# A change to a kernel

A Trainium2 kernel in raw Bass. Each change is traced through the code before it is run; then its result is given, and at the end why.

## The inputs

From the reference program:

~~~python
D_MODEL = 1024
BATCH = 1
SEQ = 256
DEPTH = 2
N_HEADS = 16
HEAD_DIM = D_MODEL // N_HEADS
N_MIXERS = 2
GRID_W = 64
NA_ROWS = 8
NA_COLS = 16
DIL_GROUPS = ((128, 1), (512, 4), (2048, 16))
N_GROUPS = len(DIL_GROUPS)
BAND_BLOCK = 128
D_FF = -(-8 * D_MODEL // (3 * 256)) * 256
RMS_EPS = 1e-6
NEG_INF = -1e30
N_A_LAYERS = (DEPTH + 1) // 2
N_B_LAYERS = DEPTH // 2
MEM_LEN = 256
EPS = 1e-6
N_NORMS = 8
D_FF_2 = 2816
RW_HEADS = 8
RW_HEAD_DIM = 64
RW_WIDTH = RW_HEADS * RW_HEAD_DIM
RW_DECAY_RANK = 64
RW_AAA_RANK = 64
RW_GATE_RANK = 128
RW_LN_EPS = 64e-5
RW_SIZES = (RW_WIDTH, RW_WIDTH, RW_WIDTH, RW_DECAY_RANK, RW_AAA_RANK, RW_GATE_RANK)
RW_IN = 3 * RW_WIDTH + RW_DECAY_RANK + RW_AAA_RANK + RW_GATE_RANK
RT_HEADS = 4
RT_KEY_DIM = 128
RT_VAL_DIM = 128
RT_WIDTH = RT_HEADS * RT_VAL_DIM
RT_CHUNK = 128
RT_ROPE_BASE = 10000.0
RT_SIZES = (RT_HEADS * RT_KEY_DIM, RT_HEADS * RT_KEY_DIM, RT_WIDTH, RT_WIDTH)
RT_IN = 2 * RT_HEADS * RT_KEY_DIM + 2 * RT_WIDTH
def setup_inputs(seed=0):
    out = dict(first_inputs(seed))
    for name, value in second_inputs(seed + 1).items():
        if name != "x":
            out[name + "_2"] = value
    return out
def setup_inputs(seed=0):
    import zlib
    import numpy as np
    out = dict(_drawn_inputs(seed))
    spreads = {}
    factors = {'mem_norm_g_2': 3.376,
     'rw_w2_2': 3.726,
     'rw_a0_2': 3.626,
     'rw_k_k_2': 2.827,
     'rw_ln_g_2': 6.831,
     'rw_ln_b_2': 6.542,
     'rt_gn_g_2': 6.495,
     'rt_gn_b_2': 6.355,
     'dsa_q_norm_g_2': 6.546,
     'dsa_kv_norm_g_2': 8.0,
     'sc_conv_b_2': 55.553}
    for name, (base, spread) in spreads.items():
        noise = np.random.default_rng([zlib.crc32(name.encode()), seed]).standard_normal(out[name].shape)
        drawn = base * np.exp(spread * noise) if base else spread * noise
        out[name] = __import__('jax').numpy.asarray(drawn.astype(out[name].dtype))
    for name, factor in factors.items():
        out[name] = (out[name] * factor).astype(out[name].dtype)
    return out
~~~

## The kernel

This version passes the check below. Parts that the changes do not touch are left out, as marked.

~~~python
from contextlib import ExitStack
import numpy as np
import concourse.bass as bass
from concourse import mybir
P = 128
D = 1024
T = 256
KT = D // P
FF = 2816
FT = FF // P
CHUNK = 2048
HEADS, HD = 16, 64
# ... lines 13 to 24 left out
VECS = [(f"{s}{i}_pre", KT) for s, i in STAGES] + [
# ... lines 26 to 60 left out
def build_program(nc, stages, wstream, xin, xtok, memin, memtok, vecs_d, gains_d, consts_d, rpb, small, out):
    NCH = n_chunks(stages)
    with ExitStack() as ctx:
# ... lines 64 to 70 left out
        NORM = {"sq": 2, "hi": KT, "lo": KT, "mv": 1, "rs": 1, "bc": 1, "rb": 1}
# ... lines 72 to 80 left out
        for s_, (kind_, _) in enumerate(stages):
            shares(f"s{s_}pre", "pre", {**NORM, "x": 4 if s_ else 0, "tr": KT if s_ else 0})
            shares(f"s{s_}", "ffn" if kind_ == "ffn" else "attn", ADDS[kind_])
            if kind_ == "xa":
                shares(f"s{s_}m", "mem", {"ld": 32, "sq": 2, "mv": 1, "rs": 1, "bc": 1, "rb": 1, "hi": KT, "lo": KT})
            shares(f"s{s_}post", "post", {"g": 16, "ob": 3, "sq": 4, "mv": 2, "rs": 2})
        shares("end", "pre", {"x": 4})
        def sg(tag, n):
            return sem(base[tag, n][0] if (tag, n) in base else f"{tag}_{n}")
        def at(tag, n, value):
            return sg(tag, n), value + (base[tag, n][1] if (tag, n) in base else 0)
        xt = sb("xt", [P, 2, D])
        x_at = nc.sbuf_base
        xh = sb("xh", [P, KT, T], F32R)
        xl = sb("xl", [P, KT, T], F32R)
# ... lines 96 to 113 left out
        XM = nc.alloc_sbuf_tensor_at("XM", [P, 2, KT * T], F32, offset=x_at)
# ... lines 115 to 188 left out
        def tile_fm(bank, half, slot, hs=xh, ls=xl, off=0, lofs=0):
            first_of = split_tag.pop() if split_tag else None
            for k in range(KT):
                if first_of:
                    nc.tensor.wait_ge(*at(first_of, "lo", k + 1))
                last = mm3(bank[:, half * T:(half + 1) * T], slot, half * KT + k, hs[:, off + k, :], ls[:, lofs + k, :],
                           k == 0, k == KT - 1)
                if mid_tile and half == 1 and k == KT // 2:
                    mid_tile.pop()()
            return last
        def pair_tm(bank, slot, hs=xh, ls=xl, off=0, lofs=0):
            for t in range(2):
                tt = slice(t * P, (t + 1) * P)
                for k in range(KT):
                    wk = slice(k * T, (k + 1) * T)
                    last = mm3t(bank[:, t * T:(t + 1) * T], whi[:, slot, wk], wlo[:, slot, wk],
                                hs[:, off + k, tt], ls[:, lofs + k, tt], k == 0, k == KT - 1)
                    if mid_tile and t == 1 and k == KT // 2:
# ... lines 207 to 217 left out
            for _ in range(3):
                link(dve, nc.vector.tensor_tensor(tmp, y, y, ALU.mult))
                link(dve, nc.vector.scalar_tensor_tensor(tmp, tmp, -0.5, x, ALU.mult, ALU.mult))
                link(dve, nc.vector.scalar_tensor_tensor(y, tmp, 1.5, y, ALU.add, ALU.mult))
        def act_hi(act, g, gs, it, c):
            if isinstance(g, int) and g + 3 >= NCH:
                return
            act.wait_ge(w_used, g + 1)
            act.wait_ge(w_raw[gs], (it + 2) * 16)
            nc.scalar.activation(whi[:, gs, :], raw[:, gs, :], ACT.Copy).then_inc(w_hi, 1)
        def dve_lo(dve, g, gs):
            if isinstance(g, int) and g + 3 >= NCH:
                return
            dve.wait_ge(w_hi, g + 4)
            nc.vector.tensor_tensor(wlo[:, gs, :], raw[:, gs, :], whi[:, gs, :].bitcast(F32),
                                    ALU.subtract).then_inc(w_lo, 1)
        def half_lo(dve, gs, part):
            v = lambda a: a[:, gs, :].rearrange("p (h x) -> p h x", h=2)[:, :, part * 512:(part + 1) * 512]
            return nc.vector.tensor_tensor(v(wlo), v(raw), v(whi).bitcast(F32), ALU.subtract)
        def first_lo(dve, j):
            dve.wait_ge(w_hi, j + 1)
            nc.vector.tensor_tensor(wlo[:, j, :], raw[:, j, :], whi[:, j, :].bitcast(F32),
                                    ALU.subtract).then_inc(w_lo, 1)
        def out_dve(dve, w, nk, beside=lambda dve, c: None):
            def body(c, g, gs, it, p, ps):
                if isinstance(g, int) and c == nk // 2 - 2 and g + 3 < NCH:
                    dve.wait_ge(w_hi, g + 4)
                    half_lo(dve, gs, 0).then_inc(w_front, 1)
                else:
                    dve_lo(dve, g, gs)
                beside(dve, c)
            chunk_loop(dve, w, nk // 2 - 1, body, peel=1, last=True)
        def act_phase(act, w, n, is_proj=False):
            chunk_loop(act, w, n, lambda c, g, gs, it, p, ps: act_hi(act, g, gs, it, c), is_proj=is_proj)
        END = FS - KT * T
        FX = F0[:, END - KT * T:END].rearrange("p (k t) -> p k t", t=T)
        GB = F0[:, END:END + D]
        JUNK = F0[:, END + D:END + 2 * D].bitcast(mybir.dt.bfloat16)
        def perm_view(a):
            return a.rearrange("p (r l) -> p l r", r=4)
        def natural(a):
            return a.rearrange("p (l r) -> p l r", r=4)
        def x_fm(tag, k):
            if tag == "s0pre":
                return FX[:, k, :]
            return acc[k % 4][:, (k // 4) * T:(k // 4 + 1) * T]
        def turn_pe(pe, t, k):
            return nc.tensor.transpose(acc[k % 4][:, (k // 4) * T + t * P:(k // 4) * T + (t + 1) * P],
                                       xt[:, t, k * P:(k + 1) * P], ident)
        def stats_pool(gp, tag, cols, c0):
            gp.wait_ge(*at(tag, "mv", 1))
            nc.gpsimd.tensor_tensor(cols, ss[:, c0:c0 + 2], power[:, 0:2], ALU.pow).then_inc(sg(tag, "rs"), 1)
        def post_pool(gp, tag):
            for t in range(2):
                gp.wait_ge(*at(tag, "mv", t + 1))
                nc.gpsimd.tensor_tensor(rsc[:, t:t + 1], ss[:, 6 + t:7 + t], power[:, 0:1], ALU.pow)\
                    .then_inc(sg(tag, "rs"), 1)
        def bcast_pe(pe, tag, rs):
            pe.wait_ge(*at(tag, "rs", 1))
            for t in range(2):
                last = nc.tensor.matmul(mb[:, t * P:(t + 1) * P], rs[:, t:t + 1].to_broadcast([P, P]), ident,
                                        start=True, stop=True)
            last.then_inc(sg(tag, "bc"), 1)
        def bcast_dve(dve, tag, dst, perm=False):
            dve.wait_ge(*at(tag, "bc", 1))
            src = mb[:, 0:T]
            nc.vector.tensor_copy(dst if not perm else perm_view(dst), src if not perm else natural(src))\
                .then_inc(sg(tag, "rb"), 1)
            dve.wait_ge(*at(tag, "rb", 1))
        def pre_hi(act, tag, gain, perm, k):
            if tag != "s0pre":
                act.wait_ge(*at(tag, "tr", k + 1))
            src = x_fm(tag, k)
            nc.scalar.activation(xh[:, k, :] if not perm else perm_view(xh[:, k, :]),
                                 src if not perm else natural(src), ACT.Copy,
                                 scale=v(gain, k)).then_inc(sg(tag, "hi"), 1)
        def pre_sq(act, tag):
            if tag != "s0pre":
                act.wait_ge(*at(tag, "x", 4))
            for t in range(2):
# ... lines 298 to 307 stand in the diff
            f = (lambda a: a) if not perm else perm_view
            n = (lambda a: a) if not perm else natural
            nc.vector.scalar_tensor_tensor(f(xl[:, k, :]), n(x_fm(tag, k)), v(gain, k), f(xh[:, k, :].bitcast(F32)),
                                           ALU.mult, ALU.subtract).then_inc(sg(tag, "lo"), 1)
        def pre_mean(dve, tag):
            dve.wait_ge(*at(tag, "sq", 2))
            nc.vector.tensor_scalar(ss[:, 8:10], ss[:, 4:6], 1.0 / D, EPS, ALU.mult, ALU.add)\
                .then_inc(sg(tag, "mv"), 1)
        def out_banks(kind):
            return [pj[0], pj[1], acc[2], acc[3]] if kind in ("na", "dil") else acc
        def post_act(act, w, tag, ob):
            for b in range(4):
                if b < 3:
                    act.wait_ge(*at(tag, "ob", b + 1))
                else:
                    act.wait_ge(w_used, w.g + 1)
                nc.scalar.activation(JUNK[:, b * 512:(b + 1) * 512], ob[b][:, :], ACT.Square, accum_out=ss[:, b:b + 1])\
                    .then_inc(sg(tag, "sq"), 1)
            act_phase(act, w, 1)
        def post_dve(dve, w, tag, half, nxt, ob):
            tmp = [Sb[:, 0, :], Sb[:, 1, :], PTb[:, 0, :], PTb[:, 1, :]]
            def scaled(b):
                dve.wait_ge(*at(tag, "sq", b + 1))
                link(dve, nc.vector.scalar_tensor_tensor(tmp[b], ob[b][:, :], half * D ** 0.5,
                                                         GB[:, (b % 2) * 512:(b % 2 + 1) * 512], ALU.mult, ALU.mult))
            def mean(t):
                dve.wait_ge(*at(tag, "sq", 2 * t + 2))
                nc.vector.scalar_tensor_tensor(ss[:, 6 + t:7 + t], ss[:, 2 * t:2 * t + 1], D * EPS,
                                               ss[:, 2 * t + 1:2 * t + 2], ALU.add, ALU.add)\
                    .then_inc(sg(tag, "mv"), 1)
            def added(t, h):
                dve.wait_ge(*at(tag, "rs", t + 1))
                x = xt[:, t, h * 512:(h + 1) * 512]
                nc.vector.scalar_tensor_tensor(x, tmp[2 * t + h], rsc[:, t:t + 1], x, ALU.mult, ALU.add)\
                    .then_inc(sg(nxt[0], "x"), 1)
            dve.wait_ge(*at(tag, "g", 16))
            scaled(0)
            mean(0)
            scaled(1)
# ... lines 347 to 362 stand in the diff
            w.g += 1
            if nxt[1]:
                for k in range(4, 6):
                    pre_lo(dve, *nxt, k)
                pre_mean(dve, nxt[0])
                for k in range(6, KT):
                    pre_lo(dve, *nxt, k)
                bcast_dve(dve, nxt[0], rP[:, :], nxt[2])
        def keep_busy(pe, n, g=0):
            for _ in range({3: 2, 4: 2, 5: 0}[n]):
                nc.tensor.matmul(mb[:, T:2 * T], ident, cst[:, 0:T], start=True, stop=True)
        def out_pe(pe, w, nk, lo_at, tag, ready, nxt, beside=lambda pe, c: None, fill=keep_busy, kt0=0,
                   ob=acc, early=0, inside=lambda pe, c: None):
            post = tag + "post"
            def last_chunk(g):
                gs, k0 = g % 3, (nk - 2 + kt0) % nk
                pe.wait_ge(w_lo, g + 1)
                pe.wait_ge(*at(tag, ready, nk))
                for b in range(4):
                    t, h = divmod(b, 2)
                    for kk in range(2):
                        wk = slice(kk * D + h * 512, kk * D + (h + 1) * 512)
                        x = mm3t(ob[b][:, :], whi[:, gs, wk], wlo[:, gs, wk], AR[:, k0 + kk, t * P:(t + 1) * P],
                                 AR[:, lo_at + k0 + kk, t * P:(t + 1) * P], False, kk == 1)
                    if b == 3:
                        x.then_inc(w_used, 1)
                    else:
                        x.then_inc(sg(post, "ob"), 1)
                if not nxt:
                    return
                fill(pe, 3, g + 1)
                pe.wait_ge(*at(nxt, "x", 1))
# ... lines 395 to 402 stand in the diff
            def body(c, g, gs, it, p, ps):
                if c == nk // 2 - 1:
                    last_chunk(g)
                    return
                pe.wait_ge(w_lo, g + 1)
                for kk in range(2):
                    pe.wait_ge(*at(tag, ready, c * 2 + kk + 1))
                    for b in range(2 if c < early else 0, 4):
                        t, h = divmod(b, 2)
                        tt = slice(t * P, (t + 1) * P)
                        kt = (2 * c + kk + kt0) % nk
                        wk = slice(kk * D + h * 512, kk * D + (h + 1) * 512)
                        x = mm3t(ob[b][:, :], whi[:, gs, wk], wlo[:, gs, wk], AR[:, kt, tt],
                                 AR[:, lo_at + kt, tt], c == 0 and kk == 0, False)
                    if kk == 0:
                        inside(pe, c)
                x.then_inc(w_used, 1)
                beside(pe, c)
            chunk_loop(pe, w, nk // 2, body, peel=nk // 2)
        def out_act(act, w, s, nk, beside=lambda act, c: None):
            def body(c, g, gs, it, p, ps):
                act_hi(act, g, gs, it, c)
                beside(act, c)
            act.dma_start(GB, gains_d[s, :, :]).then_inc(sg(f"s{s}post", "g"), 16)
            chunk_loop(act, w, nk // 2 - 1, body, peel=1, last=True)
        def proj_pe(pe, w, n, tiles):
            def body(c, g, gs, it, p, ps):
                pe.wait_ge(w_lo, g + 1)
                pe.wait_ge(pj_free, p + 1)
                j = c % 3 if isinstance(c, int) else None
                tiles(c, (gs - w.g) % 3, pj[ps], gs).then_inc(w_used, 1)
                if after_chunk:
                    after_chunk.pop(0)()
            chunk_loop(pe, w, n, body, peel=min(n, len(after_chunk)), is_proj=True)
        fronts = [0]
        def slices_pe(pe, w, n=2, fill=lambda pe, n: None):
            tag = split_tag.pop()
            if n == 2:
                pe.wait_ge(w_lo, w.g + 1)
            fronts[0] += 1
            pe.wait_ge(w_front, fronts[0])
            for c in range(n):
                pe.wait_ge(pj_free, w.p + c + 1)
            for k in range(KT):
                if k == 4:
                    pe.wait_ge(w_lo, w.g + n)
                pe.wait_ge(*at(tag, "hi", k + 1))
                for c in range(n):
                    for half in range(2):
                        o, wk = pj[(w.p + c) % 3][:, half * T:(half + 1) * T], slice((half * KT + k) * P, (half * KT + k + 1) * P)
                        for i, a in enumerate((whi, wlo)):
                            nc.tensor.matmul(o, a[:, (w.g + c) % 3, wk], xh[:, k, :], start=k == 0 and half == 0 and i == 0,
                                             stop=False, skip_group_check=True)
                pe.wait_ge(*at(tag, "lo", k + 1))
                for c in range(n):
                    for half in range(2):
                        o, wk = pj[(w.p + c) % 3][:, half * T:(half + 1) * T], slice((half * KT + k) * P, (half * KT + k + 1) * P)
                        last = nc.tensor.matmul(o, whi[:, (w.g + c) % 3, wk], xl[:, k, :], start=False,
# ... lines 461 to 472 stand in the diff
            w.p += n
            bcast_pe(pe, tag, rsc[:, 2:4])
            pe.wait_ge(*at(tag, "bc", 1))
        def score_bank(u, U, i):
            if U["H"] == 1:
                return acc[u % 2]
            if U["per"] == 2:
                return ((acc[0], acc[1]), (pj[0], pj[1]))[u % 2][i]
            return acc[i]
        def score_tile(u, U):
            return U["S"][u % len(U["S"])]
        def parts(u, U):
            S = score_tile(u, U)
            if "slots" not in U:
                return [(acc[2 + u % 2], S, PTb[:, u % 2, 0:U["nk"]])]
            PT = U["slots"][u % 2]
            return [(acc[2 + a], S[:, a * 512:(a + 1) * 512], PT[:, a * 512:(a + 1) * 512]) for a in range(2)]
        def n_parts(U):
            return 2 if "slots" in U else 1
        def head_of(u, U, a):
            n = U["nk"] // U["H"]
            S = score_tile(u, U)
            return S[:, a * n:(a + 1) * n]
        def idle(bank, n):
            for _ in range(n):
                nc.tensor.matmul(bank[:, 0:T], ident, cst[:, 0:T], start=True, stop=True)
        def attn_pe(pe, tag, units, u0, deep=2, fill=lambda i: None):
            def scores(u, U):
                back = 2 if U["H"] == 1 or U["per"] == 2 else 1
                if u >= back:
                    pe.wait_ge(*at(tag, "sm", u + 1 - back))
                if "ready" in U:
                    pe.wait_ge(pj_free, 3 + U["ready"])
                for i, (lhsT, rhs, c0, n) in enumerate(U["scores"]):
                    b = score_bank(u, U, i % U["H"])
                    last = nc.tensor.matmul(b[:, c0:c0 + n], lhsT, rhs, start=True, stop=True)
                last.then_inc(sg(tag, "s"), 1)
            def transposes(u, U):
                N = n_parts(U)
                if N == 1 and u >= 2:
                    pe.wait_ge(*at(tag, "pts", u - 1))
                idle(parts(u, U)[0][0], U.get("idle", 0))
                pe.wait_ge(*at(tag, "pn", u + 1))
                for b, (bank, S, _) in enumerate(parts(u, U)):
                    if N == 2 and u >= 1:
                        pe.wait_ge(*at(tag, "pts", 2 * u + b - 1))
                    for j in range(U["nk"] // N // P):
                        last = nc.tensor.transpose(bank[:, j * P:(j + 1) * P], S[:, j * P:(j + 1) * P], ident)
                    last.then_inc(sg(tag, "pt"), 1)
            def values(u, U):
                pe.wait_ge(*at(tag, "pts", n_parts(U) * (u + 1)))
                if U["grp"] >= deep:
                    pe.wait_ge(*at(tag, "od", U["per"] * (U["grp"] + 1 - deep)))
                if "vready" in U:
                    pe.wait_ge(pj_free, 3 + U["vready"])
                PT = U["slots"][u % 2] if "slots" in U else PTb[:, u % 2, :]
                for va, c0, o, first, fin in U["pv"]:
                    last = nc.tensor.matmul(o, va, PT[:, c0:c0 + P], start=first, stop=fin)
                last.then_inc(sg(tag, "pv"), 1)
            scores(u0, units[0])
            fill(-1)
            scores(u0 + 1, units[1])
            fill(-2)
            for i, U in enumerate(units):
                if i == 0:
                    idle(parts(u0, U)[0][0], U.get("lead", 0))
                if i + 2 < len(units):
                    scores(u0 + i + 2, units[i + 2])
                transposes(u0 + i, U)
                if i:
                    values(u0 + i - 1, units[i - 1])
                fill(i)
            values(u0 + len(units) - 1, units[-1])
        def attn_dve(dve, tag, units, u0, finish, after=lambda i: None, busy=(), first=lambda: None):
            def softmax_a(u, U):
                dve.wait_ge(*at(tag, "s", u + 1))
                back = len(U["S"])
                if u >= back:
                    dve.wait_ge(*at(tag, "pt", n_parts(U) * (u + 1 - back)))
                H = U["H"]
# ... lines 553 to 570 left out
            for i, U in enumerate(units):
# ... lines 572 to 581 left out
        def attn_act(act, tag, units, u0, finish, after=lambda i: None):
# ... lines 583 to 590 left out
            def copy_pt(u, U):
                for b, (bank, _, PT) in enumerate(parts(u, U)):
# ... lines 593 to 601 left out
            for i, U in enumerate(units):
# ... lines 603 to 618 left out
        def split_out(tag, perm, o_bank):
            def dst(a):
                return a if not perm else a.rearrange("p (l r) -> p r l", r=4)
            def src(a):
                return a if not perm else a.rearrange("p (r l) -> p r l", r=4)
# ... lines 624 to 633 left out
        def ffn(tag, s, nxt):
            sh = FS - KT * T - 5 * T
# ... lines 636 to 639 left out
            def pe_f(pe, w):
# ... lines 641 to 646 left out
                out_pe(pe, w, FT, FT, tag, "lo2", nxt)
# ... lines 648 to 690 left out
        def first_keys(w, mt):
            at_ = [0, 0, 0]
            def fill(pe, n, g=0):
                if at_[0] == 0:
                    at_[1:] = g % 3, w.p % 3
                    pe.wait_ge(w_lo, g + 1)
                    pe.wait_ge(pj_free, w.p + 1)
                    pe.wait_ge(*at(mt, "lo", KT))
                for i in range(at_[0], at_[0] + n):
                    half, k = divmod(i, KT)
                    last = mm3(pj[at_[2]][:, half * T:(half + 1) * T], at_[1], i, mem_hi[:, k, :], mem_lo[:, k, :],
                               k == 0, k == KT - 1)
                at_[0] += n
                if at_[0] == 16:
                    last.then_inc(w_used, 1)
            early_keys[mt] = fill
            return fill
# ... lines 708 to 731 left out
        def mixer(tag, kind, s, nxt):
# ... lines 733 to 766 left out
            def na_units(ps_):
# ... lines 768 to 770 left out
                for hl, t in ((0, 0), (0, 1), (1, 0), (1, 1)):
                    grp, tt, h = 2 * ps_ + hl, slice(t * P, (t + 1) * P), 4 * ps_ + 2 * hl
                    sc = [(QB[rr, hl, tt], KB[rr, hl, :], 0, T) for rr in heads]
                    pv = [(VB[:, hl, j, rr], a * T + j * P, one_bank(grp)[rr, tt], j == 0, j == 1)
                          for j in range(2) for a, rr in enumerate(heads)]
# ... lines 776 to 780 left out
            def dil_units(ps_):
# ... lines 782 to 784 left out
                for hl, t in ((0, 0), (0, 1), (1, 0), (1, 1)):
# ... lines 786 to 789 left out
                    pv = [(VB[:, i, j, rr], a * 512 + n * P, one_bank(grp)[rr, tt], n == 0, n == 3)
                          for n, (i, j) in enumerate(vs) for a, rr in enumerate(heads)]
# ... lines 792 to 796 left out
            def pe_f(pe, w):
# ... lines 798 to 819 left out
                def fill(i):
                    for _ in range(STEPS.get(i, 0)):
                        c, n = divmod(done[0], 16)
                        if n == 0:
                            pe.wait_ge(w_lo, w.g + 1)
                            pe.wait_ge(pj_free, w.p + 1)
                        half, k = divmod(n, KT)
                        o, slot = pj[w.p % 3][:, half * T:(half + 1) * T], w.g % 3
                        if c % 3 == 2:
                            wk, tt = slice(k * T, (k + 1) * T), slice(half * P, (half + 1) * P)
                            last = mm3t(o, whi[:, slot, wk], wlo[:, slot, wk], xh[:, k, tt], xl[:, k, tt],
                                        k == 0, k == KT - 1)
                        else:
                            last = mm3(o, slot, n, xh[:, k, :], xl[:, k, :], k == 0, k == KT - 1)
                        if n == 15:
                            last.then_inc(w_used, 1)
                            w.g += 1
                            w.p += 1
                        done[0] += 1
                    if i >= 10:
                        first_half(i - 10)
                def first_half(kt):
                    c, kk = divmod(kt, 2)
                    gs = (w.g + c) % 3
                    pe.wait_ge(w_lo, w.g + c + 1)
                    pe.wait_ge(*at(tag, "od", kt + 1))
                    for h in range(2):
                        wk = slice(kk * D + h * 512, kk * D + (h + 1) * 512)
                        mm3t(pj[h][:, :], whi[:, gs, wk], wlo[:, gs, wk], AR[:, kt, 0:P], AR[:, 8 + kt, 0:P],
                             kt == 0, False)
                attn_pe(pe, tag, units, 0, deep=1, fill=fill)
                pe.wait_ge(*at(tag, "od", 8))
                out_pe(pe, w, 8, 8, tag, "od", nxt, ob=out_banks(kind), early=3)
# ... lines 853 to 937 left out
        def xattn(tag, kind, s, nxt):
# ... lines 939 to 958 left out
            def pe_f(pe, w):
# ... lines 960 to 996 left out
                def tm(t):
                    for k in range(KT):
                        wk = slice(k * T, (k + 1) * T)
                        last = mm3t(pj[w.p % 3][:, half_of_bank(t)], whi[:, w.g % 3, wk], wlo[:, w.g % 3, wk],
                                    AR[:, 16 + k, tok(t)], AR[:, 24 + k, tok(t)], k == 0, k == KT - 1)
# ... lines 1002 to 1038 left out
                out_pe(pe, w, 4, 8, tag, "od", nxt, behind, inside=between)
# ... lines 1040 to 1134 left out
        def dsa(tag, kind, s, nxt):
# ... lines 1136 to 1171 left out
            def pe_f(pe, w):
# ... lines 1173 to 1268 left out
                out_pe(pe, w, 8, 8, tag, "rdy", nxt, between, first_keys(w, nmt), 4)
            def dve_f(dve, w):
# ... lines 1271 to 1308 left out
                def out_low(k):
                    kt = (k + 4) % 8
                    dve.wait_ge(S("oh"), k + 1 if k < 4 else 8)
                    src = hb[:, kt - 4, :] if kt >= 4 else pj[kt // 2][:, (kt % 2) * T:(kt % 2 + 1) * T]
                    nc.vector.tensor_tensor(AR[:, 8 + kt, :], src, AR[:, kt, :].bitcast(F32), ALU.subtract)\
# ... lines 1314 to 1461 left out
        def rwrt(tag, kind, s, nxt):
# ... lines 1463 to 1527 left out
            def pe_f(pe, w):
# ... lines 1529 to 1537 left out
                def beside(c):
# ... lines 1539 to 1544 left out
                    elif c == 9:
                        pe.wait_ge(Sx("rot"), 4)
                        for h, bank in enumerate((acc[2], acc[3], acc[0], mb)):
# ... lines 1548 to 1619 left out
                for x, src in enumerate((BT, KTt)):
# ... lines 1621 to 1739 left out
                out_pe(pe, w, 8, 8, tag, "rdy", nxt, lambda pe, c: mem_pe(pe, nmt, c), first_keys(w, nmt), 4,
                       inside=turn_y)
            def dve_f(dve, w):
# ... lines 1743 to 1762 left out
                def beside(c):
# ... lines 1764 to 1773 left out
                    elif c == 9:
                        for h, bank in enumerate((acc[2], acc[3], acc[0], mb)):
# ... lines 1776 to 2074 left out
                        .then_inc(Sx("ttc"), 1)
                zb = [acc[2], acc[3], pj[2], mb]
                def turned(lv):
                    for g in range(4):
                        act.wait_ge(Sx("ZTp"), 4 * lv + g + 1)
                        nc.scalar.activation(ZT[g], u4(zb[g]), ACT.Copy).then_inc(Sx("zt"), 1)
                turned(0)
                for lv in range(1, 6):
                    for g in range(4):
                        act.wait_ge(Sx("Qp"), 4 * (lv - 1) + g + 1)
                        nc.scalar.activation(AM[:, 4 * g:4 * g + 4, 3, :], u4(zb[g]), ACT.Copy).then_inc(Sx("Q"), 1)
                    if lv < 5:
                        turned(lv)
                    if lv < 4:
                        act_hi(act, late[lv - 1], late[lv - 1] % 3, late[lv - 1] // 3, 0)
                    if lv == 1:
                        mem_load(act, nmt)
                mem_squares(act, nmt, [a.bitcast(mybir.dt.bfloat16) for a in (PTb[:, 1, :], AMASK)])
                for t in range(2):
                    act.wait_ge(Sx("yc"), t + 1)
                    nc.scalar.activation(W1[:, t, :], YP[:, t, :], ACT.Square).then_inc(Sx("yq"), 1)
                act.dma_start(GB, gains_d[s, :, :]).then_inc(sg(f"s{s}post", "g"), 16)
                mem_high(act, nmt, mem_order[0:4])
                act_phase(act, w, 1)
                def high_y(i):
                    act.wait_ge(Sx("yf"), i + 1)
                    nc.scalar.activation(AR[:, i, :], YF[:, i, :], ACT.Copy).then_inc(Sx("rhi"), 1)
                act.wait_ge(Sx("yt"), 1)
                for i in range(4):
                    nc.scalar.activation(YF[:, i, :], pj[i // 2][:, (i % 2) * T:(i % 2 + 1) * T], ACT.Identity,
                                         scale=v("ln_g", i), bias=v("ln_b", i)).then_inc(Sx("yl"), 1)
                    if i:
                        high_y(i - 1)
                high_y(3)
                act_phase(act, w, 1)
                act.wait_ge(Sx("rdy"), 8)
                mem_high(act, nmt, mem_order[4:8])
                act_phase(act, w, 1)
            def load(act):
                for dst, src in ((DEC.rearrange("p a n -> p (a n)"), c_dram("decay")), (ROC, c_dram("rot_c")),
                                 (ROS, c_dram("rot_s")), (SCANM, c_dram("scan")), (SWP, c_dram("swap"))):
                    act.dma_start(dst, src).then_inc(Sx("ld"), 16)
                act.dma_start(WA2, small[:, SCOL["wa2"][0]:SCOL["wa2"][0] + 512]).then_inc(Sx("ld"), 16)
                act.dma_start(G2, small[:, SCOL["g2"][0]:SCOL["g2"][0] + 512]).then_inc(Sx("ld"), 16)
            def pool_f(gp):
                gp.wait_ge(Sx("rv"), 1)
                nc.gpsimd.tensor_tensor(rt_stat[:, 24:32], rt_stat[:, 16:24], power[:, 0:1].to_broadcast([P, 8]), ALU.pow)\
                    .then_inc(Sx("rr"), 1)
                gp.wait_ge(Sx("km"), 1)
                nc.gpsimd.tensor_tensor(RS16, SS16, power[:, 0:1].to_broadcast([P, 16]), ALU.pow).then_inc(Sx("kr"), 1)
                for t in range(2):
                    gp.wait_ge(Sx("yv"), t + 1)
                    nc.gpsimd.tensor_tensor(rw_stat[:, 32 * t + 24:32 * t + 32], rw_stat[:, 32 * t + 16:32 * t + 24],
                                            power[:, 0:1].to_broadcast([P, RH]), ALU.pow).then_inc(Sx("yr"), 1)
            return pe_f, dve_f, act_f, load, pool_f
        from_stage = {"ffn": lambda tag, k, s, nxt: ffn(tag, s, nxt), "na": mixer, "dil": mixer, "xa": xattn, "dsa": dsa, "rwrt": rwrt}
        plan = []
        for s, (kind, idx) in enumerate(stages):
            fns = from_stage[kind](f"s{s}", kind, s, f"s{s + 1}pre" if s + 1 < len(stages) else None)
            plan.append((s, kind, idx, fns))
        block = ctx.enter_context(nc.Block())
        def half_of(kind, idx):
            return 0.5 if kind == "ffn" and idx >= 2 else 1.0
        @block.sync
        def _(sp):
            sp.dma_start(vecs[:, :], vecs_d).then_inc(sem("in_vecs"), 16)
            sp.dma_start(FX[:, 0:4, :], xin[:, 0:4, :]).then_inc(x_in[0], 16)
            sp.dma_start(raw[:, 0, :], wstream[0, :, :]).then_inc(w_raw[0], 16)
            sp.dma_start(FX[:, 4:8, :], xin[:, 4:8, :]).then_inc(x_in[1], 16)
            sp.dma_start(cst[:, 0:384], consts_d[:, 0:384]).then_inc(sem("in_cst"), 16)
            sp.dma_start(raw[:, 1, :], wstream[1, :, :]).then_inc(w_raw[1], 16)
            sp.dma_start(xt[:, :, :], xtok).then_inc(x_in[2], 16)
            sp.dma_start(raw[:, 2, :], wstream[2, :, :]).then_inc(w_raw[2], 16)
            plan[0][3][3](sp)
            sp.dma_start(cst[:, 384:400], c_dram("slopes")).then_inc(sem("in_slopes"), 16)
            with sp.Fori(1, NCH // 3) as i:
                for j in range(3):
                    sp.wait_ge(w_lo, i * 3 + (j - 2))
                    sp.dma_start(raw[:, j:j + 1, :], wstream[bass.ds(i * 3 + j, 1), :, :].rearrange("a p n -> p a n"))\
                        .then_inc(w_raw[j], 16)
# ... lines 2155 to 2161 stand in the diff
            sp.wait_ge(sem("stored"), 16 * 4)
        @block.scalar
        def _(act):
            w = Walk()
            act.wait_ge(sem("power"), 1)
            nc.scalar.activation(rsc[:, 0:1], power[:, 0:1], ACT.Copy)
            act.wait_ge(sem("in_vecs"), 16)
            for i in range(2):
                act.wait_ge(x_in[i], 16)
                for k in range(4 * i, 4 * i + 4):
                    pre_hi(act, "s0pre", "na0_pre", False, k)
                act.wait_ge(w_raw[i], 16)
                nc.scalar.activation(whi[:, i, :], raw[:, i, :], ACT.Copy).then_inc(w_hi, 1)
            act.wait_ge(x_in[2], 16)
            pre_sq(act, "s0pre")
            act.wait_ge(w_raw[2], 16)
            nc.scalar.activation(whi[:, 2, :], raw[:, 2, :], ACT.Copy).then_inc(w_hi, 1)
            for s, kind, idx, fns in plan:
                fns[2](act, w)
                post_act(act, w, f"s{s}post", out_banks(kind))
                if s + 1 < len(plan):
                    nx = plan[s + 1]
                    pre_act(act, f"s{s + 1}pre", f"{nx[1]}{nx[2]}_pre", nx[1] == "dil")
                    if len(nx[3]) > 3:
                        nx[3][3](act)
        @block.vector
        def _(dve):
            w = Walk()
            nc.vector.memset(nt[:, :], 0.0).then_inc(pj_free, 3)
            dve.wait_ge(pj_free, 3)
            dve.wait_ge(sem("in_vecs"), 16)
            for i in range(2):
                dve.wait_ge(x_in[i], 16)
                for k in range(4 * i, 4 * i + 4):
                    pre_lo(dve, "s0pre", "na0_pre", False, k)
                first_lo(dve, i)
            pre_mean(dve, "s0pre")
            first_lo(dve, 2)
            bcast_dve(dve, "s0pre", rP[:, :])
            for s, kind, idx, fns in plan:
                fns[1](dve, w)
                if s + 1 < len(plan):
                    nx = plan[s + 1]
                    nxt = (f"s{s + 1}pre", f"{nx[1]}{nx[2]}_pre", nx[1] == "dil")
                else:
                    nxt = ("end", None, False)
                post_dve(dve, w, f"s{s}post", half_of(kind, idx), nxt, out_banks(kind))
        @block.gpsimd
        def _(gp):
            nc.gpsimd.memset(power[:, :], -0.5).then_inc(sem("power"), 1)
            gp.wait_ge(sem("power"), 1)
            stats_pool(gp, "s0pre", rsc[:, 2:4], 8)
            for s, kind, idx, fns in plan:
                if kind == "dsa":
                    gp.wait_ge(sem(f"s{s}_mv"), 1)
                    nc.gpsimd.tensor_tensor(nt[:, 8:12], nt[:, 0:4], power[:, 0:4], ALU.pow)\
                        .then_inc(sem(f"s{s}_rs"), 1)
                if kind == "rwrt":
                    fns[4](gp)
                if kind in ("dsa", "rwrt"):
                    mem_pool(gp, f"s{s + 1}m")
                post_pool(gp, f"s{s}post")
                if s + 1 < len(plan):
                    stats_pool(gp, f"s{s + 1}pre", rsc[:, 2:4], 8)
        @block.tensor
        def _(pe):
            w = Walk()
            pe.wait_ge(sem("in_cst"), 16)
            split_tag.append("s0pre")
            after_chunk.append(lambda: bcast_pe(pe, "s0pre", rsc[:, 2:4]))
            for s, kind, idx, fns in plan:
                fns[0](pe, w)
                if s + 1 < len(plan):
                    split_tag.append(f"s{s + 1}pre")
def extra_tiles(kind, idx, w):
    if kind == "xa":
        q, k = ([fm_tile(w[n][idx], h * P) for h in range(4)] for n in ("xa_wq_2", "xa_wk_2"))
        vt = [tm_tiles(w["xa_wv_2"][idx], h * P, (h + 1) * P) for h in (0, 2)]
        return k[:2] + q[:2] + vt[0] + q[2:] + k[2:] + vt[1]
    if kind == "rwrt":
# ... lines 2242 to 2251 left out
def fm_tile(W, c):
    return W[:, c:c + P].reshape(KT, P, P).transpose(1, 0, 2).reshape(P, KT * P)
def tm_tiles(W, c0, c1):
    a = np.concatenate([W[:, c0:c0 + P], W[:, c1:c1 + P]], axis=1)
    a = a.reshape(KT, P, 2 * P).transpose(1, 0, 2).reshape(P, KT * 2 * P)
    return [a[:, :KT * P], a[:, KT * P:]]
# ... lines 2258 to 2283 left out
def host_arrays(stages, w):
# ... lines 2285 to 2308 left out
    gains.update(mem_g=w["mem_norm_g_2"], mu=w["rw_mu_2"][0], w0=w["rw_w0_2"][0], a0=w["rw_a0_2"][0],
                 k_k=w["rw_k_k_2"][0], k_a=w["rw_k_a_2"][0], r_k=w["rw_r_k_2"][0], ln_g=w["rw_ln_g_2"][0],
                 ln_b=w["rw_ln_b_2"][0], gn_g=w["rt_gn_g_2"][0], gn_b=w["rt_gn_b_2"][0],
                 qn=w["dsa_q_norm_g_2"][0], kvn=w["dsa_kv_norm_g_2"][0], cw0=w["sc_conv_w_2"][0, 0],
                 cw1=w["sc_conv_w_2"][0, 1], cw2=w["sc_conv_w_2"][0, 2], cb=w["sc_conv_b_2"][0])
    vec = np.concatenate([cols(gains[n]) for n, _ in VECS], axis=1)
    fm = lambda a: np.ascontiguousarray(a.T.reshape(KT, P, T).transpose(1, 0, 2))
# ... lines 2316 to 2326 left out
    at = 63 - (p % 64)[:, None, None, None, None] + (4 * ps_[:, None, None, None, None, None] + h[:, None, None]) * 465 \
# ... lines 2328 to 2371 left out
        at, n = SCOL[name]
# ... lines 2373 to 2389 left out
~~~

## The check

Each version is built for the chip and then run in the instruction-level simulator with its race detector on. The run must end, and the outputs must be finite and agree with the reference within bounds. A version can fail by a data race, a semaphore race, a deadlock, NaN or inf, wrong values, a read of memory that it has not written, or a refusal by the build. The simulator fills memory that was never written with NaN and refuses most reads of bytes that still belong to an earlier tile.

## Change 1, to the kernel above

~~~diff
--- before.py
+++ after.py
@@ -298,10 +298,10 @@
                 nc.scalar.activation(JUNK[:, t * D:(t + 1) * D], xt[:, t, :], ACT.Square, accum_out=ss[:, 4 + t:5 + t])\
                     .then_inc(sg(tag, "sq"), 1)
         def pre_act(act, tag, gain, perm):
-            for k in range(4):
+            for k in range(6):
                 pre_hi(act, tag, gain, perm, k)
             pre_sq(act, tag)
-            for k in range(4, KT):
+            for k in range(6, KT):
                 pre_hi(act, tag, gain, perm, k)
         def pre_lo(dve, tag, gain, perm, k):
             dve.wait_ge(*at(tag, "hi", k + 1))
@@ -347,16 +347,14 @@
             scaled(2)
             added(0, 0)
             mean(1)
+            added(0, 1)
+            added(1, 0)
             scaled(3)
-            added(1, 0)
             if nxt[1]:
                 pre_lo(dve, *nxt, 0)
-            added(0, 1)
-            if nxt[1]:
-                pre_lo(dve, *nxt, 1)
             added(1, 1)
             if nxt[1]:
-                for k in range(2, 4):
+                for k in range(1, 4):
                     pre_lo(dve, *nxt, k)
                 half_lo(dve, (w.g - 1) % 3, 1).then_inc(w_lo, 1)
             dve_lo(dve, w.g, w.g % 3)
@@ -395,8 +393,12 @@
                 pe.wait_ge(*at(post, "sq", 3))
                 for k in range(3):
                     turn_pe(pe, 0, k)
-                fill(pe, 4)
+                if fill is not keep_busy:
+                    fill(pe, 4)
                 pe.wait_ge(*at(nxt, "x", 2))
+                for k in range(4, 7):
+                    turn_pe(pe, 0, k)
+                pe.wait_ge(*at(nxt, "x", 3))
                 for k in range(3):
                     turn_pe(pe, 1, k).then_inc(sg(nxt, "tr"), 1)
                 fill(pe, 4)
@@ -461,12 +463,13 @@
                                                 stop=k == KT - 1, skip_group_check=True)
                     if k == KT - 1:
                         last.then_inc(w_used, 1)
+                if k == 0:
+                    pe.wait_ge(*at(tag, "x", 4))
+                    turn_pe(pe, 0, 7)
+                    turn_pe(pe, 0, 3)
+                    turn_pe(pe, 1, 3).then_inc(sg(tag, "tr"), 1)
                 if k < 4:
-                    if k == 1:
-                        pe.wait_ge(*at(tag, "x", 4))
-                    for kt in ((), (3, 4), (5,), (6, 7))[k]:
-                        turn_pe(pe, 0, kt)
-                        turn_pe(pe, 1, kt).then_inc(sg(tag, "tr"), 1)
+                    turn_pe(pe, 1, 4 + k).then_inc(sg(tag, "tr"), 1)
                 if k == 3:
                     fill(pe, 5)
             w.g += n
@@ -2155,7 +2158,7 @@
             for g in range(NCH // 3 * 3, NCH):
                 sp.wait_ge(w_lo, g - 2)
                 sp.dma_start(raw[:, g % 3, :], wstream[g, :, :]).then_inc(w_raw[g % 3], 16)
-            for i, (h, t) in enumerate(((0, 0), (0, 1), (1, 0), (1, 1))):
+            for i, (t, h) in enumerate(((0, 0), (0, 1), (1, 0), (1, 1))):
                 sp.wait_ge(*at("end", "x", i + 1))
                 hh = slice(h * 512, (h + 1) * 512)
                 sp.dma_start(out[:, t, hh], xt[:, t, hh]).then_inc(sem("stored"), 16)
~~~

### Trace

1. The hunks in order.
 - `pre_act`: six `pre_hi` before `pre_sq` instead of four. Touches `xh`, JUNK, `ss[:, 4:6]`, semaphores hi, sq, tr.
 - `post_dve`: the order of `added` becomes (0,0), (0,1), (1,0), (1,1). `scaled(3)` moves behind `added(1,0)`, and `pre_lo(1)` moves behind `added(1,1)`. Touches `xt`, `tmp`, x, lo.
 - `last_chunk`: the first `fill(pe, 4)` is skipped for `keep_busy`. Transposes (0,4..6) are added behind x 2, and (1,0..2) now wait for x 3. Touches acc[0..2].
 - `slices_pe`: the x 4 wait moves to k = 0. (0,7), (0,3), (1,3) run there, and `turn_pe(pe, 1, 4 + k)` at k = 0..3. Touches acc[0..3], tr.
 - Sync store loop: `(h, t)` becomes `(t, h)`.

2. tr count. `last_chunk` gives three increments, for (1,0), (1,1), (1,2). `slices_pe` at k = 0 gives (1,3) as the 4th and (1,4) as the 5th; k = 1, 2, 3 give (1,5), (1,6), (1,7) as 6th to 8th. The total is 8, which matches `"tr": KT`. `pre_hi(k)` waits for k + 1, so the value names tile k in each case. Each t = 0 half precedes its t = 1 half on the PE: (0,4..6) in `last_chunk`, (0,7) and (0,3) at k = 0. The Trainium skill's TensorE page states that matmuls complete in program order, so the increment covers both halves.

3. Are the inputs of the transposes written? `turn_pe(pe, t, k)` reads 128 columns of `xt[:, t, :]` from k*128. Tiles 0..3 lie in h = 0 and 4..7 in h = 1. x = 1 is `added(0, 0)`, covering (0,0..2). x = 2 is `added(0, 1)`, covering (0,4..6). x = 3 is `added(1, 0)`, covering (1,0..2). x = 4 covers the rest, and `pe.wait_ge(*at(tag, "x", 4))` stands before (0,7), (0,3), (1,3) and every (1,4+k). Each value comes from one engine in one order, so none can stand for another half. Closed.

4. Are the banks free when written? With `ob = acc`, `scaled(0..2)` precede `added(0, 0)` on the DVE, each through `link`, so x 1 covers those reads; the ACT Squares are covered by `pe.wait_ge(*at(post, "sq", 3))`. acc[3] is read by the fourth Square and by `scaled(3)`. `scaled(3)` waits sq 4 and stands before `added(1, 1)`, so x 4 covers both, and acc[3] is first transposed into after x 4. For na and dil, ob[0] and ob[1] are pj[0] and pj[1], while acc[2] and acc[3] follow the same argument.

5. Do PE writes meet readers in the same bank during the overlap? The Trainium skill's PSUM page makes any two engines on one bank and quadrant an error, disjoint columns included. Tile 4 shares acc[0] with tile 0, and (1,4) is now written at k = 0 instead of k = 1.
 Trip k = 0: the PE has passed `hi` 1 and `pe.wait_ge(*at(tag, "lo", k + 1))` = 1 before the turn block, so `pre_hi(0)` and `pre_lo(0)` have finished with acc[0].
 Trip k = 1: lo 2 frees acc[1] for (1,5). Trip k = 2: lo 3 frees acc[2]. Trip k = 3: lo 4 frees acc[3] for (1,7), though `pre_hi(3)` may start at tr 4.
 (0,4..6) in `last_chunk` go in before tr 1, when no reader has been released. Closed.

6. Can ACT and DVE meet in one bank, now that ACT reads tiles 4 and 5 earlier? `pre_hi(4)` on acc[0] needs tr 5, which follows lo 1. `pre_hi(5)` on acc[1] needs tr 6, after lo 2. `pre_hi(6)` needs tr 7, after lo 3; `pre_hi(7)` needs tr 8, after lo 4. Within one tile, `pre_lo(k)` waits `hi` k + 1. No meeting.

7. Is there a cycle around `pre_lo(0)` before `added(1, 1)`? `pre_lo(0)` needs hi 1, hence tr 1, hence x 3 in `last_chunk`; `added(1, 0)` has already given x 3. On the ACT side, `pre_hi(0)` follows `post_act`, whose waits are on ob, on w_used of the last out chunk, and on `w_raw`; none need x 4. The PE then enters k = 0 of the slices, gets hi 1 and lo 1, and waits x 4, which the DVE gives straight after `pre_lo(0)`. `pre_lo(1)` and `pre_lo(2)` use tr 2 and 3, already given; `pre_lo(3)` uses tr 4, given at k = 0. After it, `half_lo` gives the w_lo that the PE needs at k == 4. The waits before the k loop (w_front, `pj_free`, w_lo for the first chunk when n == 2) are met by DVE work ahead of this. Closed.

8. The six-tile `pre_act`. `pre_hi(5)` needs tr 6, given at k = 1 after lo 2, which needs only hi 2. sq then follows x 4. The DVE runs `pre_lo(4)`, `pre_lo(5)` (hi 5, 6), then `pre_mean` on sq 2, then `pre_lo(6)` and on. ACT gives hi 6, sq 1..2, hi 7, 8 in that order, so `pre_mean` never stands ahead of something sq needs. tr 7 and 8 need lo 3 and lo 4 only. For "s0pre" the first block has its own loops and is not altered.

9. `post_dve` operands. `mean(1)` waits sq 4 and gives mv 2; the pool gives rs 2; `added(1, 0)` waits rs 2 and reads tmp[2], which `scaled(2)` finished under `link`. `added(0, 1)` reads tmp[1]. `added(1, 1)` reads tmp[3] after `scaled(3)`. `scaled(3)` reads GB later than before; the next GB load comes from ACT in the next stage, behind `pre_sq`'s wait for x 4. Closed.

10. The skipped fill. `keep_busy` writes mb[:, T:2T] only as ballast, while the broadcasts use mb[:, 0:T], so removing two matmuls there takes no data away. `first_keys` is a different function object and still gets 3 + 4 + 4, then 5 in the slices: 16 in all, so `at_[0] == 16` still fires its w_used increment.

11. The store. With `nxt = ("end", None, False)`, the order of `added` is (0,0), (0,1), (1,0), (1,1), and the loop now names (t, h) in that order, so store i follows the add it copies. With the old loop the second store would have named (1,0). The two changes agree.

12. Aliases of `xh`: pre_hi still starts after x values that follow the old stage's DVE work and its final output matmuls, and x 3 is later than the former x 2. Some stage bodies are left out; the printed order offers no earlier start for tile 0.

13. Weighing. No fault was found. The riskiest new access is (1,4) into acc[0] at k = 0, beside the readers of tile 0; `pe.wait_ge(*at(tag, "lo", k + 1))` at k = 0 closes it. The second is acc[3], closed by x 4 standing behind `scaled(3)`. The forecast is that the version passes.

Verdict before the run: it passes the check (chance of passing: 94 in 100).

### Result

The version passed the check. It also gave the right result on a Trainium2 chip.

## Why change 1 passed

A near version failed with a data race:

~~~text
PsumBankConflict: PSUM bank conflict (core 0): PE WRITE(acc2) and the earlier Activation READ(acc2) both use PSUM bank 2, partitions 0-31, and nothing orders them: the earlier instruction is Activation instruction #97 and engine PE is only synchronized with Activation instructions through #96.
Prior Instruction I-311 : ACT Activation wait:S[pre_tr]>=3 out=[dt.float32r@xh_set+512:[[2048, 128], [1, 256]]] in=[dt.float32@acc2_set:[[512, 128], [1, 256]], 0, dt.float32@vecs_set+10:[[173, 128], [1, 1]], 0] func=ActivationFunctionType.Copy  update:S[pre_hi]++1
[cut]
~~~

From that version to this one:

~~~diff
--- before.py
+++ after.py
@@ -299,8 +299,9 @@
                     .then_inc(sg(tag, "sq"), 1)
         def pre_act(act, tag, gain, perm):
-            for k in range(7):
+            for k in range(6):
                 pre_hi(act, tag, gain, perm, k)
             pre_sq(act, tag)
-            pre_hi(act, tag, gain, perm, 7)
+            for k in range(6, KT):
+                pre_hi(act, tag, gain, perm, k)
         def pre_lo(dve, tag, gain, perm, k):
             dve.wait_ge(*at(tag, "hi", k + 1))
@@ -463,11 +464,11 @@
                     if k == KT - 1:
                         last.then_inc(w_used, 1)
-                if k < 3:
-                    if k == 0:
-                        pe.wait_ge(*at(tag, "x", 4))
-                    for kt in ((3, 4), (5, 6), (7,))[k]:
-                        if kt in (3, 7):
-                            turn_pe(pe, 0, kt)
-                        turn_pe(pe, 1, kt).then_inc(sg(tag, "tr"), 1)
+                if k == 0:
+                    pe.wait_ge(*at(tag, "x", 4))
+                    turn_pe(pe, 0, 7)
+                    turn_pe(pe, 0, 3)
+                    turn_pe(pe, 1, 3).then_inc(sg(tag, "tr"), 1)
+                if k < 4:
+                    turn_pe(pe, 1, 4 + k).then_inc(sg(tag, "tr"), 1)
                 if k == 3:
                     fill(pe, 5)
@@ -2158,5 +2159,5 @@
                 sp.wait_ge(w_lo, g - 2)
                 sp.dma_start(raw[:, g % 3, :], wstream[g, :, :]).then_inc(w_raw[g % 3], 16)
-            for i, (h, t) in enumerate(((0, 0), (0, 1), (1, 0), (1, 1))):
+            for i, (t, h) in enumerate(((0, 0), (0, 1), (1, 0), (1, 1))):
                 sp.wait_ge(*at("end", "x", i + 1))
                 hh = slice(h * 512, (h + 1) * 512)
~~~

The easiest place to break is the last transpose into each PSUM bank, the one for t = 1 of its second tile. `x_fm` puts tiles k and k + 4 in the same bank, `acc[k % 4]`, so the PE may write tile k + 4 for t = 1 only after ACT and DVE have read tile k. Here `turn_pe(pe, 1, 4 + k)` comes after `pe.wait_ge(*at(tag, "lo", k + 1))`. `pre_lo(k)` itself waits for hi k + 1, so both reads of that bank are done.

The other writes come before their readers are released. Tiles (0,4..6) come before tr 1, and (0,7) comes before the increment of (1,3) that gives tr 4.

The near version wrote (1,5) and (1,6) at k = 1. There the PE had waited only for hi 2 and lo 2. `pre_hi(2)`, the printed read of acc2 with `wait:S[pre_tr]>=3`, was already released and not yet waited for. The message does not print the PE instruction; from the code it is likely the transpose (1,6). By the same code, (0,7) and (1,7) at k = 2 met `pre_hi(3)` on acc[3]; not run.

The deciding rule is the Trainium skill's PSUM page: two engines may not be in one bank and quadrant at the same time, disjoint columns included. The message applies the same rule. The last hunk of that diff concerns another fault: the near version already added in the order (0,0), (0,1), (1,0), (1,1), while its second store named (1,0) after x 2; the message does not report it. The near version on a chip: not run.

The trace in hindsight. The forecast was right. Step 5 decided it: it matches each last write to acc[0..3] with the lo wait before it, and it places (0,4..6) before tr 1. Step 2's count of eight tr increments and step 6's pairing of ACT with DVE also hold on recount. One clause of step 12 overstates: x 3 is not simply later than the former x 2, since it now stands before `scaled(3)`, where the former x 2 stood behind it; `scaled(3)` writes tmp[3], not `xh`, so the step's conclusion stands. 

Step 12 rests on left-out stage bodies, and step 4 takes the last attention readers of acc[0] and acc[1] in na and dil as given. The pass settles these orders for the simulator, along with the w_front and w_lo chain of step 7. The chip's right result shows no visible harm in that run.

To carry over. When transposes that share a PSUM bank are moved earlier in a loop, check for each one that the wait already passed covers every engine's last read of that bank, not just of the same columns; one trip too early is enough for a conflict.
